# A change to a kernel

A Trainium2 kernel in raw Bass. Each change is traced through the code before it is run; then its result is given, and at the end why.

## The inputs

From the reference program:

~~~python
D_MODEL = 1024
BATCH = 1
SEQ = 256
DEPTH = 2
CTX_LEN = 256
GRID_W = 64
N_HEADS = 8
QK_NOPE = 64
QK_ROPE = 32
QK_DIM = QK_NOPE + QK_ROPE
V_DIM = 64
Q_LORA = 384
KV_LORA = 256
ROPE_BASE = 10000.0
Q_BLOCK = 128
ATTN_W = N_HEADS * V_DIM
ATTN_SCALE = QK_DIM ** -0.5
POOL_WINDOWS = (2, 4, 8, 16)
POOL_GROUPS = 4
POOL_GC = 128
POOL_W = POOL_GROUPS * POOL_GC
FFT_GROUPS = 4
FFT_GC = 128
FFT_W = FFT_GROUPS * FFT_GC
N_BRANCH = 3
OFF_Q = 0
OFF_KV = OFF_Q + Q_LORA
OFF_KR = OFF_KV + KV_LORA
OFF_POOL = OFF_KR + QK_ROPE
OFF_FFT = OFF_POOL + POOL_W
OFF_GATE = OFF_FFT + FFT_W
IN_COLS = OFF_GATE + N_BRANCH * D_MODEL
D_FF = 2816
N_EXPERTS = 8
TOP_K = 2
D_FF_EXPERT = 2816
N_DENSE = (DEPTH + 1) // 2
N_MOE = DEPTH // 2
EPS = 1e-6
kernel_name = "hybrid_mla_pool_fourier_moe_dit"
_drawn_inputs = setup_inputs
def setup_inputs(seed: int = 0) -> dict:
    key = jax.random.key(seed)
    ks = iter(jax.random.split(key, 40))
    D = D_MODEL
    def nrm(shape, scale):
        return jax.random.normal(next(ks), shape, jnp.float32) * scale
    def gain(shape):
        return 1.0 + nrm(shape, 0.02)
    return {
        'x': nrm((BATCH, SEQ, D), 1.0),
        'c': nrm((BATCH, D), 1.0),
        'ctx': nrm((BATCH, CTX_LEN, D), 1.0),
        'c_ctx': nrm((D,), 1.0),
        'w_mod': nrm((DEPTH, D, 6 * D), 0.5 * D ** -0.5),
        'b_mod': nrm((DEPTH, 6 * D), 0.02),
        'g_norm1': gain((DEPTH, D)),
        'w_in': nrm((DEPTH, D, IN_COLS), D ** -0.5),
        'b_gate': nrm((DEPTH, N_BRANCH * D), 0.02),
        'g_q': gain((DEPTH, Q_LORA)),
        'w_uq': nrm((DEPTH, Q_LORA, N_HEADS, QK_DIM), Q_LORA ** -0.5),
        'g_kv': gain((DEPTH, KV_LORA)),
        'w_ukv': nrm((DEPTH, KV_LORA, N_HEADS, QK_NOPE + V_DIM), KV_LORA ** -0.5),
        'w_pool': nrm((DEPTH, POOL_GROUPS, POOL_GC, POOL_GC), POOL_GC ** -0.5),
        's_pool': 1.0 + nrm((DEPTH, POOL_W), 0.1),
        'w_oa': nrm((DEPTH, ATTN_W, D), ATTN_W ** -0.5),
        'w_ob': nrm((DEPTH, POOL_W, D), POOL_W ** -0.5),
        'w_oc': nrm((DEPTH, FFT_W, D), FFT_W ** -0.5),
        'w_out': nrm((DEPTH, D, D), D ** -0.5),
        'g_norm2': gain((DEPTH, D)),
        'ffn_w1': nrm((N_DENSE, D, D_FF), D ** -0.5),
        'ffn_w3': nrm((N_DENSE, D, D_FF), D ** -0.5),
        'ffn_w2': nrm((N_DENSE, D_FF, D), D_FF ** -0.5),
        'moe_router': nrm((N_MOE, D, N_EXPERTS), D ** -0.5),
        'moe_bias': nrm((N_MOE, N_EXPERTS), 0.01),
        'moe_w1': nrm((N_MOE, N_EXPERTS, D, D_FF_EXPERT), D ** -0.5),
        'moe_w3': nrm((N_MOE, N_EXPERTS, D, D_FF_EXPERT), D ** -0.5),
        'moe_w2': nrm((N_MOE, N_EXPERTS, D_FF_EXPERT, D), D_FF_EXPERT ** -0.5),
        'g_final': gain((D,)),
    }
def setup_inputs(seed=0):
    import zlib
    import numpy as np
    out = dict(_drawn_inputs(seed))
    spreads = {}
    factors = {'ctx': 3.38,
     'g_norm1': 5.706,
     'b_gate': 8.0,
     'g_q': 8.0,
     'g_kv': 8.0,
     'g_norm2': 3.626,
     'moe_bias': 3.604,
     'g_final': 2.732}
    for name, (base, spread) in spreads.items():
        noise = np.random.default_rng([zlib.crc32(name.encode()), seed]).standard_normal(out[name].shape)
        drawn = base * np.exp(spread * noise) if base else spread * noise
        out[name] = __import__('jax').numpy.asarray(drawn.astype(out[name].dtype))
    for name, factor in factors.items():
        out[name] = (out[name] * factor).astype(out[name].dtype)
    return out
~~~

## The kernel

This version passes the check below. Parts that the changes do not touch are left out, as marked.

~~~python
import concourse.bass as bass
from concourse import mybir
from concourse.alu_op_type import AluOpType as ALU
ACT = mybir.ActivationFunctionType
F32 = mybir.dt.float32
F32R = mybir.dt.float32r
I32 = mybir.dt.int32
U32 = mybir.dt.uint32
AX = mybir.AxisListType.X
P = 128
D = 1024
KD = D // P
SEQ = 256
T = 2 * SEQ
DEPTH = 2
# ... lines 16 to 32 left out
NF = FF // P
EXPERTS = 8
EPS = 1e-6
# ... lines 36 to 44 stand in the diff
MERGE = [(j, b) for j in range(KD) for b in (1, 2)] + [(j, 0) for j in range(KD)]
NM = len(MERGE)
BESIDE = 2 * KD
# ... lines 48 to 50 left out
CW = 256
CHUNKS = FF // CW
STEPS = ("ga", "gb", "w")
UNITS = len(STEPS) * CHUNKS
# ... lines 55 to 61 stand in the diff
    tiles = []
    for layer in range(DEPTH):
        tiles += [(("in", layer, j), KD) for j in range(NT)]
# ... lines 65 to 74 left out
        self.first, self.step, at, ends = {}, {}, 0, set()
# ... lines 76 to 99 left out
GC = 512
GT = GC // P
GROUP_UNITS = KD // 2
EARLY_GROUPS = EARLY_MODS // GT
EARLY_UNITS = EARLY_GROUPS * GROUP_UNITS
# ... lines 105 to 119 left out
    plan, done, at = {}, 0, 0
# ... lines 121 to 142 left out
FIRST_LAYER = {
# ... lines 144 to 150 left out
    "y_hi": KD, "y_lo": KD, "x_mix": KD, "mods": 8,
}
# ... lines 153 to 159 stand in the diff
}
def load_order(walk, direct_at):
    out, seen = [], set()
    def add(item):
        if item not in seen:
            seen.add(item)
            out.append(item)
    def tile(*key):
        for u in range(walk.first[key] // SPLIT_BLOCKS, walk.first[key + ("end",)] // SPLIT_BLOCKS + 1):
            add(("s", u))
# ... lines 170 to 192 left out
def build(nc, A):
# ... lines 194 to 196 left out
    base = -(-nc.sbuf_base // 32) * 32
    end = nc.sbuf_usable_end
    class Region:
        def __init__(self, at):
            self.at = at
        def take(self, name, shape, dtype=F32):
            size = 4
            for n in shape[1:]:
                size *= n
            t = nc.alloc_sbuf_tensor_at(name, shape, dtype, offset=self.at)
            self.at = -(-(self.at + size) // 32) * 32
            assert self.at <= end, (name, self.at - end)
# ... lines 209 to 214 stand in the diff
    before = fixed.take("before", [P, P])
    cond_in = fixed.take("cond_in", [P, KD, 2])
# ... lines 217 to 227 left out
    router = fixed.take("router", [P, KD, EXPERTS])
    r_bias = fixed.take("r_bias", [P, EXPERTS])
# ... lines 230 to 243 stand in the diff
    aside = Region(gw_at)
    qT = aside.take("qT", [P, 2, T])
# ... lines 246 to 248 left out
    assert aside.at == dense.at
    rope = dense.take("rope", [P, T])
    tables_at = dense.at
    dft_c = dense.take("dft_c", [P, 2 * P])
    dft_l = dense.take("dft_l", [P, 2, 2, SEQ])
    inv_n = dense.take("inv_n", [P, GROUPS, SEQ])
    on_tables = Region(tables_at)
    gate = on_tables.take("gate", [P, T])
# ... lines 257 to 262 stand in the diff
    fg = Region(free + KB * T * 4).take("fg", [P, 2, 2 * SEQ])
    pkv = mixer.take("pkv", [P, KKV, T])
    pq = mixer.take("pq", [P, KQ, T])
    kT = mixer.take("kT", [P, 2, T])
    early = Region(mixer.at)
# ... lines 268 to 272 left out
    ym_lo = Region(early.at).take("ym_lo", [P, KD, T], F32R)
# ... lines 274 to 282 left out
    sq_between = Region(h_lo_at).take("sq_between", [P, 2, T])
    def squares(tag):
        return sq_ends if tag in ("n1_0", "fin") else sq_between
    mw_b = Region(nr.at).take("mw_b", [P, START_UNITS, 2, GC])
    m_rows = Region(end // 32 * 32 - 2 * T * 4 - EARLY_GROUPS * GC * 4).take("m_rows", [2, EARLY_GROUPS * GC])
    sq_ends = Region(end // 32 * 32 - 2 * T * 4).take("sq_ends", [P, 2, T])
    lr = Region(free)
    lsq = lr.take("lsq", [P, 2, T])
    lstd = lr.take("lstd", [P, 2, T])
    ff = Region(free)
# ... lines 293 to 311 stand in the diff
    rt_logit = htok.take("rt_logit", [P, 2, EXPERTS])
    rt_top = htok.take("rt_top", [P, 2, 8])
# ... lines 314 to 323 left out
    selT = htok.take("selT", [P, 2, SEQ], F32R)
# ... lines 325 to 328 left out
    ps = [nc.alloc_psum_tensor(f"ps{b}", [P, 512], F32) for b in range(8)]
# ... lines 330 to 333 left out
    def S(name):
        if name not in sems:
            sems[name] = nc.alloc_semaphore(name)
        return sems[name]
# ... lines 338 to 363 left out
    def passed(name, p):
        return FIRST_PASS[name] * p
# ... lines 366 to 374 left out
    def _(sp):
# ... lines 376 to 387 left out
        load_small(cond_in, A["cond"]).then_inc(S("cond_in"), 16)
        load_small(*small[0]).then_inc(S("consts"), 16)
        def load_early_mods(g):
            for u in range(GROUP_UNITS * g, GROUP_UNITS * (g + 1)):
                dst = mw_a[:, u, :, :] if g < EARLY_GROUPS else mw_b[:, u - EARLY_UNITS, :, :]
                sp.dma_start(dst, A["early"][u]).then_inc(S(f"early_in{g}"), 16)
        for t, a in small[1:]:
            load_small(t, a).then_inc(S("consts"), 16)
        sp.dma_start(xT[:, :, :], A["x"]).then_inc(S("x_in"), 16)
# ... lines 397 to 399 left out
        def load_direct(n):
            if n >= DIRECT:
                s, v = direct_used(n - DIRECT)
# ... lines 403 to 411 stand in the diff
                    load_small(t, a).then_inc(S("tables"), 16)
            if kind == "s" and n == walk.first[("in", 1, 0)] // SPLIT_BLOCKS:
                sp.wait_ge(S("y_hi"), KD)
# ... lines 415 to 420 left out
        def experts(p):
            if p == 1:
                sp.wait_ge(S("x_add"), KD * (EXPERTS + 1))
            def load(v0, w, at):
                sp.wait_ge(S("e_lo_done"), passed("e_lo_done", p) + v0 + (w + 1))
                sp.dma_start(estage[:, w % STAGE, :], at).then_inc(S(f"e_in{w % STAGE}"), 16)
            with sp.Fori(0, EXPERTS // PAIR) as e2:
                v0 = e2 * (PAIR * UNITS)
# ... lines 429 to 431 left out
            for v in range(EXPERTS * UNITS + 1, PASS_UNITS):
                sp.wait_ge(S("e_lo_done"), passed("e_lo_done", p) + (v + 1))
                sp.sem_inc(S(f"e_in{v % STAGE}"), 16)
        experts(0)
        sp.wait_ge(S("most_ready"), 1)
        most_r = sp.value_load(most_i[0:1, 0:1], min_val=0, max_val=SEQ)
        with sp.If(most_r > SLOTS):
            experts(1)
        sp.wait_ge(S("out_ready"), KD)
        sp.dma_start(A["out"], o_fin[:, :, :]).then_inc(S("out_written"), 16)
        sp.wait_ge(S("out_written"), 16)
    @block.scalar
    def _(act):
        split_at = [0]
# ... lines 446 to 455 stand in the diff
            if tag == "n1_0" or tag == "fin":
                if tag == "n1_0" and k == 0:
# ... lines 458 to 469 left out
        def norm(tag, first):
# ... lines 471 to 473 left out
            if tag == "fin":
                for k in range(KD):
                    act.wait_ge(S("norm_nt"), KD * nth("fin") + k + 1)
                    act.activation(o_fin[:, k, :], nt[:, k % 2, 0:n], ACT.Copy,
                                   scale=gains[:, 2 * DEPTH, k:k + 1]).then_inc(S("out_ready"), 1)
# ... lines 479 to 483 left out
            def hi(k):
                act.wait_ge(S("norm_hf"), 2 * KD * nth(tag) + len(parts) * (k + 1))
                act.activation(h_hi[:, k, first:T], hslot(k, n), ACT.Copy).then_inc(S("norm_hhi"), 1)
            act.wait_ge(S("norm_coef"), 2 * nth(tag) + 2)
            for k in range(KD):
# ... lines 489 to 491 left out
                for s, at in parts:
                    act.activation(hslot(k, n)[:, at:at + SEQ], nt[:, k % 2, at:at + SEQ], ACT.Identity,
                                   bias=mod[:, layer, s, 3 * i * KD + k:3 * i * KD + k + 1],
                                   scale=coef[:, 2 * layer + i, s, k:k + 1]).then_inc(S("norm_hf"), 1)
# ... lines 496 to 499 left out
        act.activation(cond_t[:, :, :], cond_in[:, :, :], ACT.Tanh, scale=0.5).then_inc(S("cond_t"), 1)
        for layer in range(DEPTH):
            lc = c0(layer)
            if layer == 0:
# ... lines 504 to 506 left out
                for g in range(EARLY_GROUPS):
                    act.wait_ge(S("mod_rows"), g + 1)
                    act.activation(m_rows[:, g * GC:(g + 1) * GC], ps[2 + g][0:2, :], ACT.Copy).then_inc(S("m_rows"), 1)
# ... lines 510 to 550 left out
            for g in range(GROUPS):
                act.wait_ge(S("pool_full"), earlier("pool_full", layer) + g + 1)
                act.activation(br[:, 1, g, lc:T], ps[4 + g % 2][:, 0:T - lc], ACT.Copy,
                               scale=s_pool[:, layer, g:g + 1]).then_inc(S("br_b"), 1)
# ... lines 555 to 560 left out
            for t in range(T // P):
# ... lines 562 to 564 left out
                act.activation(v_rows(t), ps[2 + t % 2][:, :], ACT.Copy).then_inc(S("v_sb"), 1)
# ... lines 566 to 575 left out
            def probs_t(n):
# ... lines 577 to 580 left out
                act.activation(pT[:, n % 2, 0:keys], ps[4 + n % 2][:, 0:keys], ACT.Copy).then_inc(S("pT"), 1)
# ... lines 582 to 602 left out
            def merged_hi(j):
                act.wait_ge(S("y_add"), earlier("y_add", layer) + KD + j + 1)
                act.activation(ym_hi[:, j, lc:T], yacc[:, j, lc:T], ACT.Copy, scale=0.5).then_inc(S("y_hi"), 1)
# ... lines 606 to 614 left out
            if layer == 0:
                def hidden_hi(i):
                    act.wait_ge(S("fu"), i + 1)
                    if i >= USLOTS:
                        act.wait_ge(S("walked"), walk.tile("down", 0, KD - 1))
                    act.activation(u_hi[:, i % USLOTS, :], fu[:, i % 2, :], ACT.Copy).then_inc(S("u_hi"), 1)
                for half, ks in enumerate(DOWN):
                    for i in ks:
                        split_hi(walk.units_up_to("upu", i) + 1)
                        act.wait_ge(S("walked"), walk.tile("upg", i))
# ... lines 625 to 632 stand in the diff
                        split_hi(walk.units_up_to("down", half, j) + 1)
                        if half == 1:
                            square("n1_1", 0, j)
        for n in range(8):
            act.wait_ge(S("ht_full"), n + 1)
            dst = (htok_hi, htok_lo)[n // 4]
            act.activation(dst[:, n // 2 % 2, n % 2 * 512:n % 2 * 512 + 512], ps[n % 2][:, :], ACT.Copy).then_inc(S("htok"), 1)
        act.sem_inc(S("e_used"), SPLIT)
        act.wait_ge(S("rt_diff"), 2)
        act.activation(rt_w[:, :, 1], rt_w[:, :, 0], ACT.Exp).then_inc(S("rt_exp"), 1)
        def experts(p):
# ... lines 644 to 646 left out
            def hi(v0, w):
                act.wait_ge(S(f"e_in{w % STAGE}"), passed("e_in", p) + v0 * 16 + 16 * (w // STAGE + 1))
                act.wait_ge(used, passed("e_used", p) + v0 * STAGE + (w + 1))
                act.activation(ehi[:, w % SPLIT, :], estage[:, w % STAGE, :], ACT.Copy).then_inc(S("e_hi_done"), 1)
            def gathered_hi(e, x):
                for f in range(2):
                    act.wait_ge(S("ga_full"), passed("ga_full", p) + e * 4 + (4 * x + f + 1))
                    act.activation(xg_hi[:, x % 2, 4 * f:4 * f + 4, :], ps[5 + f][:, :].rearrange("p (k s) -> p k s", s=SLOTS), ACT.Copy)\
                        .then_inc(S("xg_hi"), 1)
            def turned_select(e, x):
                act.wait_ge(S("st_full"), passed("st_full", p) + e + (x + 1))
                act.activation(selT[:, x % 2, :], ps[7][:, 0:SEQ], ACT.Copy).then_inc(S("selT"), 1)
                act.activation(w_slot[:, x % 2:x % 2 + 1], ps[7][:, SEQ:SEQ + 1], ACT.Copy).then_inc(S("w_slot"), 1)
            def hidden_hi(c_, pc):
                act.wait_ge(S("tr_full"), passed("tr_full", p) + c_ + (pc + 2))
                act.activation(ehT_hi[:, pc % 2, :, :], ps[2][:, pc % 2 * 256:pc % 2 * 256 + 256].rearrange("p (b s) -> p b s", s=SLOTS), ACT.Copy)\
                    .then_inc(S("ehT_hi"), 1)
            def rows_hi(e, x, v0, w):
                act.wait_ge(used, passed("e_used", p) + v0 * STAGE + (SPLIT + w + 1))
# ... lines 666 to 672 stand in the diff
            for w in range(1, SPLIT):
                hi(0, w)
            turned_select(0, 0)
            with act.Fori(0, EXPERTS // PAIR) as e2:
                e = e2 * PAIR
                v0 = e2 * (PAIR * UNITS // STAGE)
                c_ = e2 * (PAIR * CHUNKS)
                for w in range(PAIR * UNITS):
                    x, c, kind = w // UNITS, w % UNITS // 3, STEPS[w % 3]
                    cc = x * CHUNKS + c
                    if kind == "ga":
                        if c == GATHER_AT[0] + 1:
                            gathered_hi(e, x + 1)
                        if c == GATHER_AT[1] + 1:
                            turned_select(e, x + 1)
# ... lines 688 to 694 stand in the diff
            hidden_hi(EXPERTS * CHUNKS, -1)
            rows_hi(EXPERTS, 0, EXPERTS * UNITS // STAGE, 0)
            act.sem_inc(S("e_hi_done"), PASS_UNITS - EXPERTS * UNITS - SPLIT)
# ... lines 698 to 707 left out
    def _(dve):
        split_at = [0]
        def split_lo(upto):
# ... lines 711 to 717 stand in the diff
            n = T - first
            dve.wait_ge(S("norm_ss"), KD * nth(tag) + KD)
            dve.tensor_scalar(var[:, 0:n // P], ps[6][:, 0:n // P], 1.0 / D, EPS, ALU.mult, ALU.add).then_inc(S("norm_var"), 1)
# ... lines 721 to 723 left out
            for t in range(n // P):
                ins = dve.tensor_scalar(diag[:, t, :], ident[:, :], rstd[:, t:t + 1], None, ALU.mult)
            ins.then_inc(S("norm_diag"), 1)
        def norm(tag, first):
# ... lines 728 to 736 left out
            for k in range(KD):
# ... lines 738 to 742 left out
                dve.tensor_tensor(nt[:, k % 2, 0:n], xT[:, k, first:T], ps[6][:, 0:n], ALU.mult).then_inc(S("norm_nt"), 1)
# ... lines 744 to 757 left out
        def mods(layer, first, last):
            rows = ps[7][:, 0:2 * MODS].rearrange("p (j s) -> p j s", s=2)
            for s in (0, 1):
                upto = min(last, 2 * KD) if layer == 1 and s == 0 else last
                dve.tensor_tensor(mod[:, layer, s, first:upto], rows[:, first:upto, s], b_mod[:, layer, first:upto],
                                  ALU.add).then_inc(S("mods"), 1)
# ... lines 764 to 806 left out
        for layer in range(DEPTH):
# ... lines 808 to 926 left out
            def merged_lo(j):
                dve.wait_ge(S("y_hi"), earlier("y_hi", layer) + j + 1)
                dve.scalar_tensor_tensor(ym_lo[:, j, lc:T], yacc[:, j, lc:T], 0.5, ym_hi[:, j, lc:T], ALU.mult, ALU.subtract)\
                    .then_inc(S("y_lo"), 1)
# ... lines 931 to 936 left out
            for j in range(KD):
# ... lines 938 to 951 left out
                if layer == DEPTH - 1 and j == KD - 1:
                    dve.wait_ge(S("lo_done"), walk.units)
                    dve.sem_inc(S("e_lo_done"), STAGE)
            norm(f"n2_{layer}", lc)
            if layer == 0:
                for half, ks in enumerate(DOWN):
# ... lines 958 to 973 stand in the diff
                            .then_inc(S("u_lo"), 1)
                        mod_units("upu", i)
# ... lines 976 to 1001 left out
        for t in range(2):
# ... lines 1003 to 1008 left out
            dve.tensor_tensor(rt_w[:, t, 0:1], rt_top[:, t, 1:2], rt_top[:, t, 0:1], ALU.subtract).then_inc(S("rt_diff"), 1)
            dve.tensor_tensor(mask[:, t, :], rt_one[:, t, 0, :], rt_one[:, t, 1, :], ALU.add).then_inc(S("mask"), 1)
# ... lines 1011 to 1027 left out
        def experts(p):
            if p == 1:
                dve.wait_ge(S("x_add"), KD * (EXPERTS + 1))
            def lo(v0, w):
                dve.wait_ge(S("e_hi_done"), passed("e_hi_done", p) + v0 * STAGE + (w + 1))
                dve.tensor_tensor(elo[:, w % SPLIT, :], estage[:, w % STAGE, :], ehi[:, w % SPLIT, :], ALU.subtract)\
                    .then_inc(S("e_lo_done"), 1)
            def select(e, x, first=False):
                if not first:
                    dve.wait_ge(S("st_full"), passed("st_full", p) + e + x)
# ... lines 1038 to 1040 left out
            def gathered_lo(e, x):
                for f in range(2):
                    dve.wait_ge(S("ga_full"), passed("ga_full", p) + e * 4 + (4 * x + f + 3))
                    dve.tensor_copy(xg_lo[:, x % 2, 4 * f:4 * f + 4, :], ps[5 + f][:, :].rearrange("p (k s) -> p k s", s=SLOTS))\
                        .then_inc(S("xg_lo"), 1)
            def hidden_lo(c_, pc):
                dve.wait_ge(S("ehT_hi"), passed("ehT_hi", p) + c_ + (pc + 2))
                dve.tensor_tensor(ehT_lo[:, pc % 2, :, :], ps[2][:, pc % 2 * 256:pc % 2 * 256 + 256].rearrange("p (b s) -> p b s", s=SLOTS),
                                  ehT_hi[:, pc % 2, :, :], ALU.subtract).then_inc(S("ehT_lo"), 1)
            def rows_lo(e, x):
                slot = w_slot[:, (x - 1) % 2:(x - 1) % 2 + 1]
# ... lines 1052 to 1059 stand in the diff
                    kk = 2 * k4 + i
                    dve.scalar_tensor_tensor(xT[:, kk, SEQ:T], ps[5 + k4 % 2][:, i * SEQ:(i + 1) * SEQ],
                                             mod[:, 1, 1, 5 * KD + kk:5 * KD + kk + 1], xT[:, kk, SEQ:T],
                                             ALU.mult, ALU.add).then_inc(S("x_add"), 1)
# ... lines 1064 to 1066 left out
            dve.memset(eu[:, :, :], 0.0).then_inc(S("eu"), 2)
            dve.memset(w_slot[:, 1:2], 0.0).then_inc(S("w_slot"), 1)
            for t in range(2):
                ins = dve.tensor_scalar(selT[:, 1, t * P:(t + 1) * P], iota[:, :], 0.0, None, ALU.mult)
            ins.then_inc(S("selT"), 1)
# ... lines 1072 to 1075 left out
            with dve.Fori(0, EXPERTS // PAIR) as e2:
                e = e2 * PAIR
                v0 = e2 * (PAIR * UNITS // STAGE)
                c_ = e2 * (PAIR * CHUNKS)
                for w in range(PAIR * UNITS):
                    x, c, kind = w // UNITS, w % UNITS // 3, STEPS[w % 3]
                    cc = x * CHUNKS + c
                    if kind == "ga":
# ... lines 1084 to 1086 left out
                        if c == GATHER_AT[1] + 1:
                            gathered_lo(e, x + 1)
# ... lines 1089 to 1099 stand in the diff
                        select(e, x + 1)
                    lo(v0, w + SPLIT)
# ... lines 1102 to 1105 left out
            dve.sem_inc(S("e_lo_done"), PASS_UNITS - EXPERTS * UNITS - SPLIT)
# ... lines 1107 to 1116 left out
    def _(pool):
        def load_groups(first, last):
            for u in range(first, last):
                if u >= 2:
                    pool.wait_ge(S("acc_step"), 2 * (START_UNITS + u - 1))
                pool.dma_start(gw[:, u % 2, :, :], A["groups"][u]).then_inc(S(f"group_in{u % 2}"), 16)
# ... lines 1123 to 1162 left out
    def _(pe):
        at = [0]
# ... lines 1165 to 1227 left out
        for layer in range(DEPTH):
# ... lines 1229 to 1279 left out
            slot = direct_unit(("pool", layer))
# ... lines 1281 to 1288 left out
            def queries(h):
                slot = direct_unit(("head", layer, h // 2))
# ... lines 1291 to 1297 left out
            def keys_of(h):
                slot = direct_unit(("head", layer, h // 2))
# ... lines 1300 to 1306 left out
            slot = direct_unit(("v", layer))
# ... lines 1308 to 1358 left out
            def branch(m):
                b = MERGE[m][1]
                slot = direct_unit(("proj", layer, m // 2))
# ... lines 1362 to 1460 left out
        def experts(p):
# ... lines 1462 to 1466 left out
            def gather(e, x, part, first=False):
                for f in range(2):
                    if part == 0:
                        if f == 0:
                            pe.wait_ge(S("sel"), passed("sel", p) + e * 2 + 2 * (x + 1))
                        if not first:
                            pe.wait_ge(S("x_add"), passed("x_add", p) + e * KD + KD * x)
                    else:
                        pe.wait_ge(S("xg_hi"), passed("xg_hi", p) + e * 2 + (2 * x + f + 1))
# ... lines 1476 to 1482 left out
                pe.wait_ge(S("selT"), passed("selT", p) + e + (x + 1))
                pe.wait_ge(S("w_slot"), passed("w_slot", p) + e + (x + 1))
# ... lines 1485 to 1490 left out
            def turn(c_, pc):
                pe.wait_ge(S("eu"), passed("eu", p) + c_ + (pc + 3))
                for i in range(2):
                    ins = pe.transpose(ps[2][:, pc % 2 * 256 + i * P:pc % 2 * 256 + (i + 1) * P], eu[:, pc % 2, i * P:(i + 1) * P], ident[:, :])
                ins.then_inc(S("tr_full"), 1)
# ... lines 1496 to 1502 stand in the diff
                    o = ps[cc % 2][:, :]
                    cols = slice(i * 512, i * 512 + 512)
                    pe.matmul(o, xg_hi[:, x % 2, kk, :], hi[:, cols], start=(kk == 0), stop=False)
                    pe.matmul(o, xg_hi[:, x % 2, kk, :], lo[:, cols], start=False, stop=False)
                    ins = pe.matmul(o, xg_lo[:, x % 2, kk, :], hi[:, cols], start=False, stop=(kk == KD - 1))
                ins.then_inc(used, 1)
            def down(c_, pc, c, v0, w):
                hi, lo = split_unit(v0, w)
                pe.wait_ge(S("ehT_lo"), passed("ehT_lo", p) + c_ + (pc + 2))
                for i in range(2):
                    a_hi, a_lo = ehT_hi[:, pc % 2, i, :], ehT_lo[:, pc % 2, i, :]
# ... lines 1514 to 1522 left out
            def scatter(e, x, fills):
                if 0 in fills:
                    pe.wait_ge(S("y_lo_e"), passed("y_lo_e", p) + e * 2 + 2 * (x + 1))
                    pe.wait_ge(S("selT"), passed("selT", p) + e + (x + 1))
                for k4 in fills:
                    if k4 < 2:
                        pe.wait_ge(S("xg_lo"), passed("xg_lo", p) + e * 2 + (2 * x + k4 + 1))
                    else:
                        pe.wait_ge(S("x_add"), passed("x_add", p) + e * KD + (KD * x + 2 * (k4 - 1)))
# ... lines 1532 to 1539 stand in the diff
            for f in range(2):
                pe.matmul(ps[3 + f][:, :], selT[:, 1, 0:P], htok_hi[:, 0, 0:512], start=True, stop=False)
            with pe.Fori(0, EXPERTS // PAIR) as e2:
                e = e2 * PAIR
                v0 = e2 * (PAIR * UNITS)
                c_ = e2 * (PAIR * CHUNKS)
                for w in range(PAIR * UNITS):
                    x, c, kind = w // UNITS, w % UNITS // 3, STEPS[w % 3]
                    cc = x * CHUNKS + c
                    if kind == "ga":
                        if c == 0:
# ... lines 1551 to 1560 stand in the diff
                        down(c_, cc - 1, (c - 1) % CHUNKS, v0, w)
                        if c in SCATTER_AT:
                            scatter(e, x, (0, 1) if c == SCATTER_AT[0] else (2, 3))
# ... lines 1564 to 1566 left out
            down(EXPERTS * CHUNKS, -1, CHUNKS - 1, EXPERTS * UNITS, 0)
            scatter(EXPERTS, 0, range(KD // 2))
            pe.sem_inc(used, PASS_UNITS - EXPERTS * UNITS - 1)
# ... lines 1570 to 1581 left out
def _constants():
# ... lines 1583 to 1590 left out
    for r in range(ROPE):
        axis, second, f = r // 16, r // 8 % 2, r % 8
# ... lines 1593 to 1611 left out
def layout(i):
# ... lines 1613 to 1628 left out
        at = {"kv": off_kv, "q": 0, "fft": off_fft, "pool": off_pool}[name[:-1]] + g * P
        return w[:, at:at + P]
    split = []
    for key, _ in split_stream():
# ... lines 1633 to 1648 left out
        if any(key == pair[1] for pair in TOGETHER):
            second, first = split.pop(), split.pop()
            split.append(np.stack([first, second], axis=1).reshape(-1, P, P))
    split = np.concatenate(split, axis=0)
    split = split.reshape(-1, SPLIT_BLOCKS, P, P).transpose(0, 2, 1, 3).reshape(-1, P, SPLIT_BLOCKS * P)
# ... lines 1654 to 1682 left out
    up = np.stack([i["moe_w1"][0], i["moe_w3"][0]], axis=0)
    up = up.reshape(2, EXPERTS, 2, 4, P, CHUNKS, CW).transpose(1, 5, 2, 4, 3, 0, 6)
    up = up.reshape(EXPERTS, CHUNKS, 2, P, 4 * 2 * CW)
# ... lines 1686 to 1699 left out
        "split": split, "direct": np.stack(direct), "early": mod_groups([(0, g) for g in range((EARLY_UNITS + START_UNITS) // GROUP_UNITS)]),
# ... lines 1701 to 1715 left out
~~~

## The check

Each version is built for the chip and then run in the instruction-level simulator with its race detector on. The run must end, and the outputs must be finite and agree with the reference within bounds. A version can fail by a data race, a semaphore race, a deadlock, NaN or inf, wrong values, a read of memory that it has not written, or a refusal by the build. The simulator fills memory that was never written with NaN and refuses most reads of bytes that still belong to an earlier tile.

## Change 1, to the kernel above

~~~diff
--- before.py
+++ after.py
@@ -36,9 +36,10 @@
 MODS = 6 * KD
 SPLIT_BLOCKS = 16
 DIRECT_BLOCKS = 8
-STAGE = 6
+STAGE = 11
 SPLIT = 3
 DIRECT = 3
+DENSE_STAGE = 3
 DENSE_SPLIT = 2
 TILES = ["kv0", "kv1", "kr", "q0", "q1", "q2"] + [f"fft{g}" for g in range(GROUPS)] + [f"pool{g}" for g in range(GROUPS)]
 NT = len(TILES)
@@ -55,7 +56,7 @@
 PAIR = 2
 SLOTS = 128
 MOE_UNITS = EXPERTS * UNITS + 1
-PASS_UNITS = -(-(EXPERTS * UNITS + SPLIT) // 12) * 12
+PASS_UNITS = -(-(EXPERTS * UNITS + SPLIT) // (STAGE * SPLIT)) * STAGE * SPLIT
 SCATTER_AT = (1, 2)
 GATHER_AT = (4, 6)
 def split_stream():
@@ -153,7 +154,7 @@
 _CHUNKS, _GATHERS = EXPERTS * CHUNKS, EXPERTS + 1
 FIRST_PASS = {
     "e_in": 16 * PASS_UNITS // STAGE, "e_hi_done": PASS_UNITS, "e_lo_done": PASS_UNITS, "e_used": PASS_UNITS,
-    "et": _CHUNKS, "em": _CHUNKS, "eu": _CHUNKS + 2, "tr_full": _CHUNKS + 1, "ehT_hi": _CHUNKS + 1, "ehT_lo": _CHUNKS + 1,
+    "et": _CHUNKS, "eu": _CHUNKS + 2, "tr_full": _CHUNKS + 1, "ehT_hi": _CHUNKS + 1, "ehT_lo": _CHUNKS + 1,
     "sel": 2 * _GATHERS, "ga_full": 4 * _GATHERS, "xg_hi": 2 * _GATHERS, "xg_lo": 2 * _GATHERS,
     "st_full": _GATHERS, "selT": _GATHERS + 1, "w_slot": _GATHERS + 1,
     "y_hi_e": 2 * _GATHERS, "y_lo_e": 2 * _GATHERS, "sc_full": 4 * _GATHERS, "x_add": KD * _GATHERS,
@@ -209,6 +210,7 @@
             return t
     fixed = Region(base)
     xT = fixed.take("xT", [P, KD, T])
+    y_rows = Region(base).take("y_rows", [P, KD, T], F32R)
     ones = fixed.take("ones", [P, P])
     ident = fixed.take("ident", [P, P])
     iota = fixed.take("iota", [P, P])
@@ -230,14 +232,10 @@
     stat = fixed.take("stat", [P, 4, 4])
     phase = fixed.at
     dense = Region(phase)
-    stage = dense.take("stage", [P, 3, SPLIT_BLOCKS * P])
+    stage = dense.take("stage", [P, DENSE_STAGE, SPLIT_BLOCKS * P])
     whi = dense.take("whi", [P, DENSE_SPLIT, SPLIT_BLOCKS, P], F32R)
     wlo = dense.take("wlo", [P, DENSE_SPLIT, SPLIT_BLOCKS, P], F32R)
     dw = dense.take("dw", [P, DIRECT, DIRECT_BLOCKS, P])
-    mw_a = Region(dense.at).take("mw_a", [P, EARLY_UNITS, 2, GC])
-    h_hi = dense.take("h_hi", [P, KD, T], F32R)
-    h_lo_at = dense.at
-    h_lo = dense.take("h_lo", [P, KD, T], F32R)
     gw_at = dense.at
     gw = dense.take("gw", [P, 2, 2, GC])
     acc = dense.take("acc", [P, 2, 2, GC])
@@ -257,6 +255,10 @@
     gm = on_tables.take("gm", [P, T])
     rt = on_tables.take("rt", [P, T])
     assert on_tables.at <= dense.at
+    mw_a = Region(dense.at).take("mw_a", [P, EARLY_UNITS, 2, GC])
+    h_hi = dense.take("h_hi", [P, KD, T], F32R)
+    h_lo_at = dense.at
+    h_lo = dense.take("h_lo", [P, KD, T], F32R)
     free = dense.at
     mixer = Region(free)
     br = mixer.take("br", [P, BRANCHES, KB, T])
@@ -293,19 +295,15 @@
     u_hi = ff.take("u_hi", [P, USLOTS, T], F32R)
     u_lo = ff.take("u_lo", [P, USLOTS, T], F32R)
     ft = ff.take("ft", [P, 2, T])
-    fm = ff.take("fm", [P, T])
     fu = ff.take("fu", [P, 2, T])
     ex = Region(phase)
     estage = ex.take("estage", [P, STAGE, 4 * 512])
     ehi = ex.take("ehi", [P, SPLIT, 4 * 512], F32R)
     elo = ex.take("elo", [P, SPLIT, 4 * 512], F32R)
     et = ex.take("et", [P, 2, CW])
-    em = ex.take("em", [P, 2, CW])
     eu = ex.take("eu", [P, 2, CW])
     ehT_hi = ex.take("ehT_hi", [P, 2, 2, SLOTS], F32R)
     ehT_lo = ex.take("ehT_lo", [P, 2, 2, SLOTS], F32R)
-    y_hi = ex.take("y_hi", [P, D], F32R)
-    y_lo = ex.take("y_lo", [P, D], F32R)
     htok = Region(max(ex.at, nr.at))
     htok_hi = htok.take("htok_hi", [P, 2, D], F32R)
     htok_lo = htok.take("htok_lo", [P, 2, D], F32R)
@@ -403,9 +401,9 @@
                 sp.wait_ge(s, v)
             sp.dma_start(dw[:, n % DIRECT, :, :], A["direct"][n]).then_inc(S(f"direct_in{n % DIRECT}"), 16)
         def load_split(u):
-            if u >= 3:
-                sp.wait_ge(S("lo_done"), u - 2)
-            sp.dma_start(stage[:, u % 3, :], A["split"][u]).then_inc(S(f"split_in{u % 3}"), 16)
+            if u >= DENSE_STAGE:
+                sp.wait_ge(S("lo_done"), u - DENSE_STAGE + 1)
+            sp.dma_start(stage[:, u % DENSE_STAGE, :], A["split"][u]).then_inc(S(f"split_in{u % DENSE_STAGE}"), 16)
         for at, (kind, n) in enumerate(load_order(walk, direct_at)):
             if at == 3:
                 for t, a in tables:
@@ -446,10 +444,10 @@
         def split_hi(upto):
             while split_at[0] < min(upto, walk.units):
                 u = split_at[0]
-                act.wait_ge(S(f"split_in{u % 3}"), 16 * (u // 3 + 1))
+                act.wait_ge(S(f"split_in{u % DENSE_STAGE}"), 16 * (u // DENSE_STAGE + 1))
                 if u >= DENSE_SPLIT:
                     act.wait_ge(S("walked"), walk.unit(u - DENSE_SPLIT))
-                act.activation(whi[:, u % DENSE_SPLIT, :, :], stage[:, u % 3, :].rearrange("p (b c) -> p b c", c=P), ACT.Copy)\
+                act.activation(whi[:, u % DENSE_SPLIT, :, :], stage[:, u % DENSE_STAGE, :].rearrange("p (b c) -> p b c", c=P), ACT.Copy)\
                     .then_inc(S("hi_done"), 1)
                 split_at[0] += 1
         def square(tag, first, k):
@@ -625,8 +623,8 @@
                         if i == 0:
                             act.wait_ge(S("norm_hlo"), KD * nth("n2_0") + KD)
                         if i >= 2:
-                            act.wait_ge(S("fm"), i - 1)
-                        act.activation(ft[:, i % 2, :], ps[i % 2][:, :], ACT.Tanh, scale=0.5).then_inc(S("ft"), 1)
+                            act.wait_ge(S("fu"), i - 1)
+                        act.activation(ft[:, i % 2, :], ps[i % 2][:, :], ACT.Silu).then_inc(S("ft"), 1)
                         split_hi(walk.units_up_to("upu", i) + 2)
                         hidden_hi(i)
                     for j in range(KD):
@@ -666,7 +664,7 @@
                 act.wait_ge(S("w_slot"), passed("w_slot", p) + e + (x + 1))
                 act.wait_ge(S("sc_full"), passed("sc_full", p) + e * 4 + 4 * (x + 1))
                 for f in range(2):
-                    act.activation(y_hi[:, f * 512:f * 512 + 512], ps[3 + f][:, :], ACT.Copy,
+                    act.activation(y_rows[:, 2 * f:2 * f + 2, 0:SEQ], ps[3 + f][:, :].rearrange("p (a c) -> p a c", a=2), ACT.Copy,
                                    scale=w_slot[:, (x - 1) % 2:(x - 1) % 2 + 1]).then_inc(S("y_hi_e"), 1)
             hi(0, 0)
             gathered_hi(0, 0)
@@ -688,7 +686,7 @@
                         hidden_hi(c_, cc - 1)
                     if kind == "gb":
                         act.wait_ge(used, passed("e_used", p) + v0 * STAGE + (SPLIT + w + 1))
-                        act.activation(et[:, cc % 2, :], ps[cc % 2][:, 0:CW], ACT.Tanh, scale=0.5).then_inc(S("et"), 1)
+                        act.activation(et[:, cc % 2, :], ps[cc % 2][:, 0:CW], ACT.Silu).then_inc(S("et"), 1)
                     if kind == "w" and c == 0:
                         rows_hi(e, x, v0, w)
                     hi(v0, w + SPLIT)
@@ -711,7 +709,7 @@
             while split_at[0] < min(upto, walk.units):
                 u = split_at[0]
                 dve.wait_ge(S("hi_done"), u + 1)
-                dve.tensor_tensor(wlo[:, u % DENSE_SPLIT, :, :], stage[:, u % 3, :].rearrange("p (b c) -> p b c", c=P),
+                dve.tensor_tensor(wlo[:, u % DENSE_SPLIT, :, :], stage[:, u % DENSE_STAGE, :].rearrange("p (b c) -> p b c", c=P),
                                   whi[:, u % DENSE_SPLIT, :, :], ALU.subtract).then_inc(S("lo_done"), 1)
                 split_at[0] += 1
         def inverse_root(tag, first):
@@ -958,16 +956,10 @@
                     for i in ks:
                         split_lo(walk.units_up_to("upu", i) + 1)
                         dve.wait_ge(S("ft"), i + 1)
-                        if i >= 1:
-                            dve.wait_ge(S("fu"), i)
-                        dve.scalar_tensor_tensor(fm[:, :], ft[:, i % 2, :], 1.0, ps[i % 2][:, :], ALU.add, ALU.mult)\
-                            .then_inc(S("fm"), 1)
-                        dve.wait_ge(S("fm"), i + 1)
                         dve.wait_ge(S("walked"), walk.tile("upu", i))
                         if i >= 2:
                             dve.wait_ge(S("u_hi"), i - 1)
-                        dve.scalar_tensor_tensor(fu[:, i % 2, :], fm[:, :], 0.5, ps[2 + i % 2][:, :], ALU.mult, ALU.mult)\
-                            .then_inc(S("fu"), 1)
+                        dve.tensor_tensor(fu[:, i % 2, :], ft[:, i % 2, :], ps[2 + i % 2][:, :], ALU.mult).then_inc(S("fu"), 1)
                         split_lo(walk.units_up_to("upu", i) + 2)
                         dve.wait_ge(S("u_hi"), i + 1)
                         dve.tensor_tensor(u_lo[:, i % USLOTS, :], fu[:, i % 2, :], u_hi[:, i % USLOTS, :], ALU.subtract)\
@@ -1052,8 +1044,8 @@
                 dve.wait_ge(S("w_slot"), passed("w_slot", p) + e + (x + 1))
                 for f in range(2):
                     dve.wait_ge(S("y_hi_e"), passed("y_hi_e", p) + e * 2 + (2 * x + f + 1))
-                    dve.scalar_tensor_tensor(y_lo[:, f * 512:f * 512 + 512], ps[3 + f][:, :], slot,
-                                             y_hi[:, f * 512:f * 512 + 512], ALU.mult, ALU.subtract).then_inc(S("y_lo_e"), 1)
+                    dve.scalar_tensor_tensor(y_rows[:, 4 + 2 * f:6 + 2 * f, 0:SEQ], ps[3 + f][:, :].rearrange("p (a c) -> p a c", a=2), slot,
+                                             y_rows[:, 2 * f:2 * f + 2, 0:SEQ], ALU.mult, ALU.subtract).then_inc(S("y_lo_e"), 1)
             def add_rows(e, x, k4):
                 dve.wait_ge(S("sc_full"), passed("sc_full", p) + e * 4 + (4 * x + k4 + 5))
                 for i in range(2):
@@ -1089,11 +1081,7 @@
                         hidden_lo(c_, cc - 1)
                     if kind == "gb":
                         dve.wait_ge(S("et"), passed("et", p) + c_ + (cc + 1))
-                        dve.scalar_tensor_tensor(em[:, cc % 2, :], et[:, cc % 2, :], 1.0, ps[cc % 2][:, 0:CW], ALU.add, ALU.mult)\
-                            .then_inc(S("em"), 1)
-                        dve.wait_ge(S("em"), passed("em", p) + c_ + (cc + 1))
-                        dve.scalar_tensor_tensor(eu[:, cc % 2, :], em[:, cc % 2, :], 0.5, ps[cc % 2][:, CW:2 * CW], ALU.mult, ALU.mult)\
-                            .then_inc(S("eu"), 1)
+                        dve.tensor_tensor(eu[:, cc % 2, :], et[:, cc % 2, :], ps[cc % 2][:, CW:2 * CW], ALU.mult).then_inc(S("eu"), 1)
                     if kind == "w" and c == 0:
                         rows_lo(e, x)
                     if kind == "w" and c == SCATTER_AT[1] + 1:
@@ -1496,7 +1484,7 @@
             def split_unit(v0, w):
                 pe.wait_ge(S("e_lo_done"), passed("e_lo_done", p) + v0 + (STAGE + w + 1))
                 return ehi[:, w % SPLIT, :], elo[:, w % SPLIT, :]
-            def up(c_, cc, x, v0, w, second):
+            def up(cc, x, v0, w, second):
                 hi, lo = split_unit(v0, w)
                 for i in range(4):
                     kk = i + 4 * second
@@ -1532,8 +1520,9 @@
                     for i in range(2):
                         kk = 2 * k4 + i
                         o = ps[5 + k4 % 2][:, i * SEQ:(i + 1) * SEQ]
-                        pe.matmul(o, y_hi[:, kk * P:(kk + 1) * P], selT[:, (x - 1) % 2, :], start=True, stop=False)
-                        ins = pe.matmul(o, y_lo[:, kk * P:(kk + 1) * P], selT[:, (x - 1) % 2, :], start=False, stop=True)
+                        at = kk % 2 * P
+                        pe.matmul(o, y_rows[:, kk // 2, at:at + P], selT[:, (x - 1) % 2, :], start=True, stop=False)
+                        ins = pe.matmul(o, y_rows[:, 4 + kk // 2, at:at + P], selT[:, (x - 1) % 2, :], start=False, stop=True)
                     ins.then_inc(S("sc_full"), 1)
             gather(0, 0, 0, first=True)
             gather(0, 0, 1, first=True)
@@ -1551,10 +1540,10 @@
                             pe.wait_ge(S("xg_hi"), passed("xg_hi", p) + e * 2 + 2 * (x + 1))
                             pe.wait_ge(S("xg_lo"), passed("xg_lo", p) + e * 2 + 2 * (x + 1))
                         pe.wait_ge(S("eu"), passed("eu", p) + c_ + (cc + 1))
-                        up(c_, cc, x, v0, w, 0)
+                        up(cc, x, v0, w, 0)
                     elif kind == "gb":
                         turn(c_, cc - 1)
-                        up(c_, cc, x, v0, w, 1)
+                        up(cc, x, v0, w, 1)
                     else:
                         if c == 1:
                             pe.wait_ge(S("y_lo_e"), passed("y_lo_e", p) + e * 2 + 2 * (x + 1))
~~~

### Trace

1. Hunks in order.
 - Constants: `STAGE` 6 to 11, new `DENSE_STAGE = 3`, `PASS_UNITS` rounded to `STAGE * SPLIT`.
 - `FIRST_PASS` loses "em".
 - `y_rows` is a new F32R view at `base`, over `xT`. `mw_a`, `h_hi` and `h_lo` move behind the tables.
 - `fm`, `em`, `y_hi` and `y_lo` are dropped; `estage` grows to 11 slots.
 - Dense loads and splits use `DENSE_STAGE`.
 - ACT uses `Silu` into `ft` and `et`; DVE does one `tensor_tensor` into `fu` and `eu`.
 - ACT now waits on `fu` in place of `fm`.
 - Row results go to `y_rows`, and the scatter matmuls read them. `up` loses an argument, at both calls.

2. Do the new counts still close? CHUNKS = 11, UNITS = 33, EXPERTS*UNITS = 264, PAIR*UNITS = 66. PASS_UNITS = ceil(267/33)*33 = 297, a multiple of 11 and of 3. Since 66 % 11 = 0 and 66 % 3 = 0, slots keep their names over Fori trips. ACT and DVE have v0 = 6*e2, so v0*STAGE = 66*e2 and v0*16 = 96*e2, six DMAs per slot per trip. On the last trip e2 = 3 these are 198 and 288. Unit w = 65 has slot 10 and waits for 288 + 16*6 = 384 = 16*24; its global number is 263, and 263//11+1 = 24. The counts agree.

3. The tail. `rows_hi(EXPERTS, 0, EXPERTS * UNITS // STAGE, 0)` gives 24*11 = 264 and waits for used >= 268. ACT's 3 plus 265 PE units are 268. ACT splits units 0..266 and adds 30, making 297. DVE ends at 11+267+30 = 308 = 297+11. PE adds 297-264-1 = 32, so used is 300 = 297+3. SP's padding runs v = 265..296, the last wait being 297. The wait for v = 265 is 266, reached when unit 254 is split, and ACT needs e_in1 at 16*25 for 265, which v = 265 supplies. No circle forms. Each e_in slot gets 27 increments, 432 = 16*297/11. Pass 1 starts with e_lo_done 308 against the first waits 298 to 308, and e_used 300 against 298 to 300.

4. Can one e_in wait be met by a different increment? The load of w waits for e_lo_done >= w+1, which is unit w-11 split, and that split followed the slot's previous DMA. One increment per semaphore is in flight, as the Trainium skill's DMA page advises about one semaphore per in-flight slot. The dense side keeps u-3+1 = u-2, unchanged.

5. Layout, relative to `phase`. stage 24576, whi 40960, wlo 57344, dw 69632. gw and acc take it to 86016, rope to 88064, and the tables (1024+4096+4096) to 97280. h_hi ends at 113664 and h_lo at 130048, so `free` is still 130048. estage ends at 11*8192 = 90112, ehi at 114688, elo at 139264, et 141312, eu 143360, ehT_hi 145408, ehT_lo 147456.

6. Are the first 11 expert loads safe? They start after `dve.sem_inc(S("e_lo_done"), STAGE)` at the last out tile of layer 1, before `norm("n2_1")`. They now cover dw, the gw/qT area, rope and 2048 bytes of the tables (gate). h_hi starts at 97280, above 90112, so n2_1 does not share it with the loads. The projections, heads and gates feed yacc, then ym_hi/ym_lo, then the out matmuls whose last result precedes this increment. The waits of that j loop are in lines 938 to 951, left out. The old slots 3 to 5 lay on whi and wlo, so an end of the PE's dense work at this point was already needed.

7. ehi (90112 to 114688) lies on h_hi. ACT writes it only after `ht_full` 8 and `rt_diff` 2, so the transposes and router are through. elo follows through e_hi_done. The memset of eu comes on DVE after the routing results, which need the whole normalized input. In the final norm DVE waits for norm_ss, which follows PE's experts, so scratch under elo or ehT is ordered.

8. mw_a starts at 97280. Its unit count is not printed. The old one started at 69632, with rope at 118784 and tables loaded early without a visible wait. If it filled h_hi and h_lo (8 units, 32768 bytes), it ends at 130048, exactly `free`. A larger count would reach into the mixer area; the deciding lines are left out.

9. Space: htok starts at max(147456, nr.at). nr and several htok members are left out, so no total can be formed. Any growth over the old start max(116736, nr.at) depends on nr.at. This stays a build risk.

10. y_rows: does writing xT's bytes destroy live data? The writes touch columns 0:SEQ only. Layer 1 works on `lc:T` in its mixer output, and the visible add writes `xT[:, kk, SEQ:T]`. Context columns are needed last by the first norm of layer 1, far before the experts. Row index: f = 1 writes rows 2,3, holding columns 512..1023; kk = 5 reads row 2, at = 128, which is column 640 = 5*128. kk = 7 reads row 3, at 128, column 896. Low rows are 4..7, f = 1 at 6:8. The mapping is right. ACT write, DVE write and matmul reads keep their y_hi_e, y_lo_e and sc_full waits. The bytes are disjoint from the running adds. Both views of SBUF start at partition 0, output is F32R, and the PSUM operand is the only one, read as 2 by 256 inside one bank.

11. Silu: formerly 0.5*x*(1+tanh(x/2))*u, which is silu(x)*u. The new product is the same; the ScalarE page lists Silu. The extra table switch costs time only. DVE's `tensor_tensor` has one PSUM input, legal under the PSUM page's limit of one.

12. Dense waits. ft slot i%2 was read by fu of i-2, count i-1: `act.wait_ge(S("fu"), i - 1)` closes it. fu's slot is guarded against ACT's read by u_hi >= i-1, and against u_lo(i-2) by the previous trip's u_hi >= i, since u_hi(i-1) waited for fu(i-1), which DVE issues after u_lo(i-2); u_hi >= i+1 implies that fu landed before u_lo reads it. PE's release of ps[i%2] is in lines 1362 to 1460, left out. fu i follows ft i, so a wait on fu covers the ACT read. A wait there on fm would hang, but no such line is printed.

13. Expert waits. For cc = 5 PE waits for eu >= 6 = 2 + chunks 0..3, so both readers of ps[1] for chunk 3 are finished. ACT's et write at gb waits for unit w used; that unit follows `turn(cc-1)`, which needs eu of chunk cc-1, so et's old slot is read. DVE's eu overwrite follows hidden_lo(cc-1), whose ehT_hi implies turn(cc-1) finished. DVE reads the same bank as ACT only after et, so no collision. No printed wait on em remains.

14. Weighing: every printed count and alias closes. What remains is unseen: SBUF total, mw_a's size, and a possible fm wait on PE. The riskiest new access is the first-wave load into estage slots 7 to 10 over dw and the gate area, closed by the placement of `dve.sem_inc(S("e_lo_done"), STAGE)` at the last out tile. The forecast is a pass.

Verdict before the run: it passes the check (chance of passing: 77 in 100).

### Result

The version passed the check.

## Why change 1 passed

A near version failed with a data race:

~~~text
RaceCondition: Single-core race (core 0)
WRITE(h_hi_75) without proper synchronization with prior op WRITE(estage_119) that updates e_in8 to 16, but this WRITE only waited on e_in8 >= 0. The prior op is SDMA packets on HWDGE queue of SP (qSPDynamicHW) engines 0,1,2,3,4,5,6,7,8,9,10,11,12,13,14,15 (#160 on engine 0).
Prior Instruction I-489 :  SP DMACopy out=[dt.float32@estage_119_set+16384:[[22528, 128], [1, 2048]], R64[SP_bcreg0_lo:SP_bcreg0_hi]] in=[dt.float32@in_moe_set:R[SP_tmp_487][[2048, 128], [1, 2048]], R64[SP_bcreg0_lo:SP_bcreg0_hi]] queue=qSPDynamicHW mode=Copy oob_is_err=True cce_op=AluOpType.bypass single_packet=False ant_dge_precooked=True  update:S[e_in8]+=16
[cut]
~~~

From that version to this one (the hunks that bear on the fault; 13 others are left out):

~~~diff
--- before.py
+++ after.py
@@ -232,12 +233,8 @@
     phase = fixed.at
     dense = Region(phase)
-    stage = dense.take("stage", [P, 3, SPLIT_BLOCKS * P])
+    stage = dense.take("stage", [P, DENSE_STAGE, SPLIT_BLOCKS * P])
     whi = dense.take("whi", [P, DENSE_SPLIT, SPLIT_BLOCKS, P], F32R)
     wlo = dense.take("wlo", [P, DENSE_SPLIT, SPLIT_BLOCKS, P], F32R)
     dw = dense.take("dw", [P, DIRECT, DIRECT_BLOCKS, P])
-    mw_a = Region(dense.at).take("mw_a", [P, EARLY_UNITS, 2, GC])
-    h_hi = dense.take("h_hi", [P, KD, T], F32R)
-    h_lo_at = dense.at
-    h_lo = dense.take("h_lo", [P, KD, T], F32R)
     gw_at = dense.at
     gw = dense.take("gw", [P, 2, 2, GC])
@@ -259,4 +256,8 @@
     rt = on_tables.take("rt", [P, T])
     assert on_tables.at <= dense.at
+    mw_a = Region(dense.at).take("mw_a", [P, EARLY_UNITS, 2, GC])
+    h_hi = dense.take("h_hi", [P, KD, T], F32R)
+    h_lo_at = dense.at
+    h_lo = dense.take("h_lo", [P, KD, T], F32R)
     free = dense.at
     mixer = Region(free)
~~~

The easiest break is where the expert loads begin before the dense phase has ended. `dve.sem_inc(S("e_lo_done"), STAGE)` releases 11 loads, and `norm(f"n2_{layer}", lc)` comes after it on DVE; ACT's half of that norm writes `h_hi`. Nothing orders those norm writes after the loads, so the addresses must be disjoint.

Counted from `phase`, `estage` ends at 11 × 8192 = 90112. In this version `h_hi = dense.take(...)` comes after the tables, so it starts at 97280, which leaves 7168 bytes between them.

In the near version `h_hi` was taken right after `dw`, at 69632. The message names the DMA I-489 to `estage_119_set+16384` with a row of 22528 = 11 × 2048 elements. Offset 16384 elements is byte 65536, so this is slot 8, bytes 65536 to 73728, which shares 69632 to 73728 with `h_hi`. The later writer waited only for `e_in8 >= 0`. That it is the last `n2_1` norm is likely, since the text is cut. Slots 9 and 10 would also have overlapped (not run separately).

The deciding rule comes from the message: a write over a DMA's destination must be ordered after that DMA's completion, and here no wait on `e_in8` did that. The DMA page agrees that only the full count means the data has landed. The `Silu` and `fm`/`em` edits do not bear on this race.

The trace in hindsight. The forecast was right. Step 6 decided it, with "h_hi starts at 97280, above 90112"; steps 5 and 7 supply the addresses and the wait before `ehi` reuses `h_hi`. Step 14 ranks the loads over `dw` and the gate area as riskiest, while the near version broke at `h_hi`, the place that step 6 had already closed.

Steps 6, 8, 9 and 12 rest partly on left-out lines. The pass settles, for the check, the space total, the size of `mw_a`, a leftover wait on `fm` in PE and the dense reads under the first loads. It settles nothing about the chip.

To carry over. When a staging ring over an earlier phase's memory gets more slots and its first loads are released before that phase ends, add up the ring's new end in bytes. Compare it with every buffer that the old phase still writes or reads after the release.
